# A change to a kernel

A Trainium2 kernel in raw Bass. Each change is traced through the code before it is run; then its result is given, and at the end why.

## The inputs

From the reference program:

~~~python
D_MODEL = 1024
BATCH = 1
SEQ = 256
DEPTH = 2
CHUNK = 64
N_EVEN = (DEPTH + 1) // 2
N_ODD = DEPTH // 2
EPS = 1e-6
NEG_INF = -1e30
HEAD_DIM = 64
A_HEADS = 8
A_KV_HEADS = 2
A_GROUP = A_HEADS // A_KV_HEADS
A_WINDOW = 128
A_WIN_CHUNKS = A_WINDOW // CHUNK
B_HEADS = 8
B_LEFT_CHUNKS = 8
B_MAX_REL = 256
A_Q_W = A_HEADS * HEAD_DIM
A_KV_W = A_KV_HEADS * HEAD_DIM
B_W = B_HEADS * HEAD_DIM
IN_W = A_Q_W + 2 * A_KV_W + 3 * B_W
IN_SPLITS = [A_Q_W, A_Q_W + A_KV_W, A_Q_W + 2 * A_KV_W, A_Q_W + 2 * A_KV_W + B_W, A_Q_W + 2 * A_KV_W + 2 * B_W]
MIX_W = A_Q_W + B_W
C_HEADS = 16
C_Q_LORA = 384
C_KV_LORA = 256
C_NOPE = 64
C_ROPE = 32
C_QK = C_NOPE + C_ROPE
C_V = 64
ROPE_THETA = 10000.0
Q_BLOCK = 128
D_FF = 2816
N_EXPERTS = 8
TOP_K = 2
EXPERT_FF = 3584
kernel_name = "hybrid_chunk_causal_swa_u2_mla_moe"
~~~

The reference program's inputs, by name, type and shape:

~~~text
x: float32 [1, 256, 1024]
ev_attn_norm: float32 [1, 1024]
ev_w_in: float32 [1, 1024, 2304]
ev_a_q_norm: float32 [1, 64]
ev_a_k_norm: float32 [1, 64]
ev_a_sinks: float32 [1, 8]
ev_b_q_norm: float32 [1, 64]
ev_b_k_norm: float32 [1, 64]
ev_b_rel_bias: float32 [1, 8, 513]
ev_w_out: float32 [1, 1024, 1024]
ev_ffn_norm: float32 [1, 1024]
ev_w_gate: float32 [1, 1024, 2816]
ev_w_up: float32 [1, 1024, 2816]
ev_w_down: float32 [1, 2816, 1024]
od_attn_norm: float32 [1, 1024]
od_w_dq: float32 [1, 1024, 384]
od_q_a_norm: float32 [1, 384]
od_w_uq: float32 [1, 384, 1536]
od_w_dkv: float32 [1, 1024, 288]
od_kv_a_norm: float32 [1, 256]
od_w_ukv: float32 [1, 256, 2048]
od_q_norm: float32 [1, 96]
od_k_norm: float32 [1, 96]
od_w_o: float32 [1, 1024, 1024]
od_ffn_norm: float32 [1, 1024]
od_router: float32 [1, 1024, 8]
od_e_gate: float32 [1, 8, 1024, 3584]
od_e_up: float32 [1, 8, 1024, 3584]
od_e_down: float32 [1, 8, 3584, 1024]
~~~

## The kernel

This version passes the check below. Parts that the changes do not touch are left out, as marked.

~~~python
from contextlib import ExitStack
import numpy as np
import concourse.bass as bass
from concourse import mybir
ALU = mybir.AluOpType
ACT = mybir.ActivationFunctionType
AX = mybir.AxisListType
F32 = mybir.dt.float32
F32R = mybir.dt.float32r
I32 = mybir.dt.int32
U32 = mybir.dt.uint32
P = 128
# ... lines 13 to 20 left out
HD = 64
# ... lines 22 to 37 left out
RING = 7
PIECE = KD * NW
# ... lines 40 to 48 left out
E_RING = 8
E_PIECE = RING * PIECE // E_RING
E_KIND = 8
E_PIECES = 3 * E_KIND
E_UNITS = E_PIECE // NW
# ... lines 54 to 122 left out
    def add(stage, src, nk, n, place, kind="", c=0):
# ... lines 124 to 149 left out
    for j, (stage, src, nk, n) in enumerate(small):
# ... lines 151 to 162 left out
    k, d = divmod(u - 2 * E_KIND * E_UNITS, 2)
    return "down", k, d
def quarter_order():
    order = list(range(3 * E_KIND * E_UNITS // 2))
    for first in (21, 49):
        order[first:first + 7] = [first + i for i in (0, 3, 4, 1, 5, 2, 6)]
    return order
E_ORDER = quarter_order()
def units_at(n):
    return [2 * E_ORDER[n] + m for m in range(2)]
def piece_at(n):
    return max(units_at(n)) // E_UNITS
def new_piece(n):
    return n == 0 or piece_at(n) > max(piece_at(m) for m in range(n))
def last_use(i):
    return max(n for n in range(len(E_ORDER)) for u in units_at(n) if u // E_UNITS == i)
def ended_banks(kind, n):
    i0 = 0 if kind == "gate" else E_KIND
    uses = lambda b: [m for m in range(len(E_ORDER)) for u in units_at(m)
                      if u % E_UNITS == b and i0 <= u // E_UNITS < i0 + E_KIND]
    return [b for b in range(E_UNITS) if max(uses(b)) == n]
def ended_by(kind, n):
    return sum(len(ended_banks(kind, m)) for m in range(n + 1))
def place_of(q):
    return E_PLACES[q % len(E_PLACES)]
def same_place_before(q):
    return max(r for r in range(q - len(E_PLACES), q) if place_of(r) == place_of(q))
def trunk(nc, a, out):
    x_in, const = a["x"], a["const"]
    weights = {"w_in": a["ev_w_in"], "w_out": a["ev_w_out"], "w_gate": a["ev_w_gate"], "w_up": a["ev_w_up"],
               "w_down": a["ev_w_down"], "w_dq": a["od_w_dq"], "w_uq": a["od_w_uq"], "w_dkv": a["od_w_dkv"],
               "w_ukv": a["od_w_ukv"], "w_o": a["od_w_o"]}
    pieces, quarters = plan(weights)
    NQ = len(quarters)
    EQ = E_PIECES * E_UNITS // 2
    uses = [0] * RING
    uses[0] = -1
    for p in pieces:
        p["turn"] = uses[p["place"]]
        uses[p["place"]] += 1
    stage_pieces = lambda s: [n for n, p in enumerate(pieces) if p["stage"] == s]
    with ExitStack() as ctx:
        def sb(name, shape, dt=F32):
            return ctx.enter_context(nc.sbuf_tensor(name, shape, dt))
# ... lines 207 to 212 stand in the diff
        xres = flat[:, 0:TB * D].rearrange("p (t d) -> p t d", t=TB)
        h = sb("h", [P, TB, D])
        hT_hi = sb("hT_hi", [P, KD, SEQ], F32R)
        hT_lo = sb("hT_lo", [P, KD, SEQ], F32R)
        aT_hi = sb("aT_hi", [P, 5, SEQ], F32R)
        aT_lo = sb("aT_lo", [P, 5, SEQ], F32R)
        gs = flat[:, TB * D:TB * D + TB * NW].rearrange("p (t n) -> p t n", t=TB)
        act_t = sb("act_t", [P, TB, NW])
        y = flat[:, TB * D + TB * NW:]
        cst = sb("cst", [P, C_ALL])
        ones = sb("ones", [P, P])
        g_cols = sb("g_cols", [P, G_ALL])
        gq = sb("gq", [P, C_QK])
        gk = sb("gk", [P, C_QK])
        sinks = sb("sinks", [P, A_HEADS])
        sinks_neg = sb("sinks_neg", [P, A_HEADS])
        steep = sb("steep", [P, A_HEADS])
        eps = sb("eps", [P, 1])
        ss = sb("ss", [P, 68])
        rt = sb("rt", [P, 68])
        rinv = sb("rinv", [P, 68])
        nmax = sb("nmax", [P, 2, 4])
        mx = sb("mx", [P, 2, 2])
        esum = sb("esum", [P, 2, 4])
        den = sb("den", [P, 2, 2])
        kr = sb("kr", [P, TB, C_ROPE])
        ident = cst[:, C_ID:C_ID + P]
        NORM = 66
        scratch = ring[:, 5:7, :].rearrange("p a b -> p (a b)")
        proj = scratch[:, 0:TB * IN_W].rearrange("p (t n) -> p t n", t=TB)
        kv = scratch[:, 0:4096].rearrange("p (t n) -> p t n", t=TB)
        qc = scratch[:, 4096:7168].rearrange("p (t n) -> p t n", t=TB)
        kbuf = scratch[:, 7168:7168 + KBUFS * TB * C_QK].rearrange("p (b t n) -> p b t n", b=KBUFS, t=TB)
        hf = h[:, :, :].rearrange("p t n -> p (t n)")
        gsf = flat[:, TB * D:TB * D + TB * NW]
        g_rows = gsf[0:G_ALL, 0:P]
        acf = act_t[:, :, :].rearrange("p t n -> p (t n)")
        qkT = hf[:, 0:1024].rearrange("p (b n) -> p b n", b=2)
        qT0 = hf[:, 0:512].rearrange("p (b n) -> p b n", b=2)
        kT0 = hf[:, 512:1024].rearrange("p (b n) -> p b n", b=2)
        sq_q = hf[:, 0:1024].rearrange("p (t n) -> p t n", t=TB)
        sq_k = hf[:, 1024:1280].rearrange("p (t n) -> p t n", t=TB)
        sq_b = {1: hf[:, 1280:1792], 2: ring[:, 2, 0:1024], 3: ring[:, 2, 1024:1536]}
        b_cols = {1: (B_Q, 2 * NW), 2: (2 * NW, 3 * NW), 3: (3 * NW, B_V)}
        sc = [hf[:, 1024:1024 + LANES], hf[:, 1024 + LANES:1024 + 2 * LANES], acf[:, 0:LANES]]
        pn = gsf[:, 0:2 * LANES].rearrange("p (b n) -> p b n", b=2)
        pT = [y[:, 0:LANES], y[:, LANES:2 * LANES], acf[:, LANES:2 * LANES]]
        turned_k = acf[:, 0:TB * C_ROPE].rearrange("p (t n) -> p t n", t=TB)
        turned_q = acf.rearrange("p (t h n) -> p t h n", t=TB, h=C_HEADS)
        key_squares = [hf[:, 1536:2048], acf[:, 0:512], gsf[:, 0:512], hf[:, 1024:1536]]
        def q_squares(t, j):
            c0, c1 = (g * C_QK for g in Q_GROUPS[j])
            if t == 0:
                return hf[:, c0:c1]
            return gsf[:, c0:c1] if j < 2 else y[:, 0:c1 - c0]
        def rope_heads(t, g0, g1):
            return (qc[:, t, :].rearrange("p (h n) -> p h n", n=C_QK)[:, g0:g1, C_NOPE:], turned_q[:, t, g0:g1],
                    rope_q[:, t, :])
        rope_q, rope_k = (y[:, c:c + 2 * TB * C_ROPE].rearrange("p (t n) -> p t n", t=TB)
                          for c in (TB * Q_LORA, TB * Q_LORA + 2 * TB * C_ROPE))
        bias0 = scratch[:, 4608:4608 + B_HEADS * P].rearrange("p (h n) -> p h n", h=B_HEADS)
        bias1 = scratch[:, 5632:5632 + 2 * B_HEADS * P].rearrange("p (h n) -> p h n", h=B_HEADS)
        lat = y[:, 0:TB * Q_LORA].rearrange("p (t n) -> p t n", t=TB)
        lkv = gsf[:, 0:TB * (KV_LORA + C_ROPE)].rearrange("p (t n) -> p t n", t=TB)
# ... lines 277 to 282 stand in the diff
        lo_ready = sem("lo_ready")
        quarter_used = sem("quarter_used")
        x_loaded = [sem("x_loaded_0"), sem("x_loaded_1")]
        consts_loaded = sem("consts_loaded")
        tables_loaded = sem("tables_loaded")
        rows_loaded = sem("rows_loaded")
        steep_set = sem("steep_set")
        gains_loaded = sem("gains_loaded")
        ones_set = sem("ones_set")
        eps_set = sem("eps_set")
        gains_turned = sem("gains_turned")
        gain_cols_ready = sem("gain_cols_ready")
        act_step = sem("act_step")
        dve_step = sem("dve_step")
        norm_sqrt = sem("norm_sqrt")
        rinv_ready = sem("rinv_ready")
        h_ready = sem("h_ready")
        first_hot = sem("first_hot")
        weighed = sem("weighed")
        hT_turned = sem("hT_turned")
        hT_hi_ready = sem("hT_hi_ready")
        hT_lo_ready = sem("hT_lo_ready")
        copied_act = sem("copied_act")
        copied_dve = sem("copied_dve")
        x_added = sem("x_added")
        squared = sem("squared")
        head_ss = sem("head_ss")
        query_summed = sem("query_summed")
        head_sqrt = sem("head_sqrt")
        head_rinv = sem("head_rinv")
        queries_ready = sem("queries_ready")
        steep_rinv = sem("steep_rinv")
        q_scaled = sem("q_scaled")
        ropes_set = sem("ropes_set")
        dve_rinv = sem("dve_rinv")
        pool_step = sem("pool_step")
        normed_pool = sem("normed_pool")
        braw_loaded = sem("braw_loaded")
        bias_ready = sem("bias_ready")
        k_ready = sem("k_ready")
        qk_turned = sem("qk_turned")
        qkT_ready = sem("qkT_ready")
        scored = sem("scored")
        score_taken = sem("score_taken")
# ... lines 327 to 372 left out
        def o_place(dst, g):
            m = g % HEADS0
            r = 64 * (m % 2)
            return dst[r:r + 64, m // 2, :]
# ... lines 377 to 391 left out
        def in_copy(i, t):
            n = lin[i]["n"]
            dst, src = dest["in"](t, i, n), bank[4 + 2 * (i % 2) + t][:, 0:n]
            if i == 0:
                dst = dst.rearrange("p (g two d) -> p two g d", two=2, d=HD)
                src = src.rearrange("p (two g d) -> p two g d", two=2, d=HD)
            return dst, src
# ... lines 399 to 423 left out
        route = sb("route", [P, 16, TB * N_EXP])
        pos_t = sb("pos_t", [P, TB, SLOTS + 1])
        gate_t = sb("gate_t", [P, TB, SLOTS + 1])
        cnt = sb("cnt", [P, 8, N_EXP])
        ids_f = sb("ids_f", [P, SLOTS + 2])
        ids = sb("ids", [1, SLOTS + 2], I32)
        cur = sb("cur", [P, TB])
        pick_t = sb("pick_t", [P, TB, 3])
        idx_t = sb("idx_t", [P, 3], U32)
        idx_next, idx_cur, zero_u = (idx_t[:, i:i + 1] for i in range(3))
        gates = sb("gates", [P, 7])
# ... lines 435 to 453 left out
        spread = ones[:, :].rearrange("p (t j e) -> p t j e", t=TB, j=N_EXP)
        out_halves = out[0].rearrange("s (b d) -> (s b) d", b=2)
        router = y[:, 0:KD * N_EXP]
        logitsT = y[0:N_EXP, NW:NW + SEQ]
        logits_done = sem("logits_done")
        logits_copied = sem("logits_copied")
        spare_ready = sem("spare_ready")
        mask_ready = sem("mask_ready")
        counted = sem("counted")
        route_ready = sem("route_ready")
        gain_row_loaded = sem("gain_row_loaded")
        cur_ready = sem("cur_ready")
        slot_ready = sem("slot_ready")
        e_hi = sem("e_hi")
        e_lo = sem("e_lo")
        e_silu = sem("e_silu")
        e_hidden = sem("e_hidden")
        e_turned = sem("e_turned")
        e_aT_hi = sem("e_aT_hi")
        e_aT_lo = sem("e_aT_lo")
        e_once = sem("e_once")
        n_rows = sem("n_rows")
        n_used = sem("n_used")
        n_silu = sem("n_silu")
        n_block = sem("n_block")
        n_hidden = sem("n_hidden")
        n_turned = sem("n_turned")
        n_actT_ready = sem("n_actT_ready")
        sorted_ready = sem("sorted_ready")
        x_stored = sem("x_stored")
        placed = sem("placed")
        idx_ready = sem("idx_ready")
        idx_taken = sem("idx_taken")
        gate_taken = sem("gate_taken")
        rows_turned = sem("rows_turned")
        y_ready = sem("y_ready")
        scattered = sem("scattered")
        FACTOR = {"in": (NORM, rinv_ready, 1), "dq": (NORM, rinv_ready, 3), "dkv": (NORM, rinv_ready, 3),
                  "uq": (2, lat_rinv, 1), "ukv": (64, lat_rinv, 2)}
        HEAD_SUMS0 = 5
        SPLIT_FIRST = {1: "ffn", 2: "dq"}
        ROW_ENDS = [pieces[stage_pieces(s)[-1]]["q1"] - 1 for s in ("out", "ffn")]
        X_ADDS = {0: 0, 1: 4, 2: 8, 3: 12}
# ... lines 497 to 502 stand in the diff
        def upto(s, each, more):
            loop, fixed = s
            return each * fixed + more if loop is None else loop * each + (each * fixed + more)
        def opening(s):
# ... lines 507 to 512 stand in the diff
        @block.sync
        def _(sp):
            def load_rows(which):
                if which == "bias":
                    for dst, keys in ((bias0, P), (bias1, 2 * P)):
                        src = bass.AP(a["ev_b_rel_bias"].tensor, MAX_REL + 1 - P,
                                      [[1, P], [2 * MAX_REL + 1, B_HEADS], [1, keys]])
                        sp.dma_start(dst, src).then_inc(braw_loaded, 16)
                else:
                    sp.dma_start(sinks[:, :], a["ev_a_sinks"].to_broadcast([P, A_HEADS])).then_inc(rows_loaded, 16)
                    sp.dma_start(gq[:, :], a["od_q_norm"].to_broadcast([P, C_QK])).then_inc(rows_loaded, 16)
                    sp.dma_start(gk[:, :], a["od_k_norm"].to_broadcast([P, C_QK])).then_inc(rows_loaded, 16)
            sp.dma_start(cst[:, 0:C_TRI], const[:, 0:C_TRI]).then_inc(consts_loaded, 16)
            for half in range(2):
                cols = slice(half * NW, (half + 1) * NW)
                sp.dma_start(xres[:, :, cols], x_in[0].rearrange("(t p) d -> p t d", p=P)[:, :, cols])\
                  .then_inc(x_loaded[half], 16)
                for j in (2 * half, 2 * half + 1):
                    sp.dma_start(ring[:, 0, j * QUARTER:(j + 1) * QUARTER].rearrange("p (k n) -> p k n", k=2),
                                 pieces[0]["src"][:, 2 * j:2 * j + 2, :]).then_inc(first_arrived[j], 16)
            for n, p in enumerate(pieces):
                if n == 0:
                    continue
                if n == 1:
                    for j in range(4):
                        sp.dma_start(ring[:, 1, j * QUARTER:(j + 1) * QUARTER].rearrange("p (k n) -> p k n", k=2),
                                     p["src"][:, 2 * j:2 * j + 2, :])\
                          .then_inc(second_arrived[j] if j < 3 else arrived[p["place"]], 16)
                    sp.dma_start(cst[:, C_TRI:], const[:, C_TRI:]).then_inc(tables_loaded, 16)
                    load_rows("bias")
                    continue
                if n == 3:
                    load_rows("gains")
                before = [m for m in range(n) if pieces[m]["place"] == p["place"]]
                if before:
                    sp.wait_ge(lo_ready, pieces[before[-1]]["q1"])
                if p["stage"] == "ffn" and p["place"] >= 5 and all(pieces[m]["stage"] != "ffn" for m in before):
                    sp.wait_ge(pv_done, HEADS0)
                if p["stage"] == "ffn" and p["place"] == 2:
# ... lines 552 to 565 stand in the diff
                    sp.wait_ge(lo_ready, max(p["q1"] for p in pieces if p["place"] in under))
                    if 5 in under or 6 in under:
# ... lines 568 to 585 stand in the diff
                    if i < E_RING:
# ... lines 587 to 593 stand in the diff
            last = over + (PAIRS - 1)
            for pair in range(PLAIN):
                load_narrow((None, pair))
                load_wide((None, pair))
            with sp.Fori(0, over + (PAIRS - 1 - PLAIN)) as u:
                load_narrow((u, PLAIN))
                load_wide((u, PLAIN))
            load_narrow((last, 0))
            sp.wait_ge(x_stored, 16)
        def lat_at(k):
            b, half = (k // 2, k % 2) if k < 3 else (2, k - 3)
            return bank[b][:, half * SEQ:(half + 1) * SEQ]
        def late_bank(k):
            return bank[(2, 3, 0, 5)[k - KD // 2]]
        def experts_pe(pe, three, turn_norm):
            def idle_matmuls(n):
                for _ in range(n):
                    pe.matmul(bank[6][:, :], aT_hi[:, 1, 0:P], aT_hi[:, 1:3, :].rearrange("p a n -> p (a n)"),
                              start=True, stop=True)
            def logits(k):
                pe.wait_ge(hT_lo_ready, 3 * KD + k + 1)
                es = slice(k * N_EXP, (k + 1) * N_EXP)
                return three(bank[4][0:N_EXP, 0:SEQ], aT_hi[:, 0, es], aT_lo[:, 0, es], hT_hi[:, k, :], hT_lo[:, k, :],
                             k == 0, k == KD - 1)
            for k in range(KD // 2):
                logits(k)
            for t in range(TB):
                pe.wait_ge(x_added, X_ADDS[3] - TB + t + 1)
                for k in range(KD // 2, KD):
                    mm = pe.transpose(late_bank(k)[:, t * P:(t + 1) * P], xres[:, t, k * P:(k + 1) * P], ident)
                    if t == TB - 1:
                        mm.then_inc(hT_turned, 1)
            idle_matmuls(3)
            for k in range(KD // 2, KD):
                mm = logits(k)
            mm.then_inc(logits_done, 1)
            pe.wait_ge(logits_copied, 1)
            for t in range(TB):
                mm = pe.transpose(bank[4][:, SEQ + t * N_EXP:SEQ + (t + 1) * N_EXP],
                                  logitsT[:, t * P:(t + 1) * P], ident[0:N_EXP, 0:N_EXP])
            mm.then_inc(logits_done, 1)
            idle_matmuls(9)
            pe.wait_ge(mask_ready, 1)
            mask = lambda t: route[:, 0, t * N_EXP:(t + 1) * N_EXP]
# ... lines 638 to 664 left out
            def quarter(s, n):
                pe.wait_ge(lo_ready, upto(s, EQ, NQ + n + 1))
# ... lines 667 to 676 left out
            def wide(s):
# ... lines 678 to 680 left out
                        half, r = divmod(4 * g + b, HALF_K)
                        at = half * HALF_K * P
                        mm = pe.transpose(bank[T_BANK[g % 2]][:, b * P:(b + 1) * P],
                                          ye_act[:, at + r:at + HALF_K * P:HALF_K], ident)
                    mm.then_inc(e_turned, 1)
                up0 = E_KIND * E_UNITS // 2
                down0 = 2 * up0
                for n in range(EQ):
                    if n in (0, 2):
                        pe.wait_ge(e_lo, upto(s, 2, n // 2 + 1))
                    if n == 3 and not opening(s):
                        pe.wait_ge(gate_taken, upto(s, 2, 1))
                    if n == up0:
                        pe.wait_ge(idx_ready, upto(s, 2, 2))
                    if up0 <= n < up0 + 4:
                        pe.wait_ge(e_silu, upto(s, E_UNITS, min(2 * (n - up0) + 1, E_UNITS - 1)))
                    if n == down0 - 1:
                        pe.wait_ge(e_silu, upto(s, E_UNITS, E_UNITS))
                        turn(0)
                    if n >= down0 and (n - down0) % 4 == 0:
                        pe.wait_ge(e_aT_lo, upto(s, 7, (n - down0) // 4 + 1))
                    quarter(s, n)
                    if n >= down0 and (n - down0) % 4 == 1 and n + 4 < EQ:
                        turn((n - down0) // 4 + 1)
                    if n == 1 and opening(s):
                        pe.wait_ge(slot_ready, 1)
                        place()
                    if n == 21:
                        pe.wait_ge(slot_ready, upto(s, 2, 2))
                        place()
                    if n == 72:
                        picked_narrow_rows()
            def narrow(s):
                def turn(g):
                    pe.wait_ge(n_hidden, upto(s, 4, 2 if g == 0 else 4))
                    first, tiles = N_TURNS[g]
                    for b in range(tiles):
                        half, r = divmod(first + b, HALF_K // 2)
                        at = half * HALF_K * P // 2
                        mm = pe.transpose(bank[N_T_BANK[g % 2]][:, b * P:(b + 1) * P],
                                          n_act[:, at + r:at + HALF_K * P // 2:HALF_K // 2], ident)
                    mm.then_inc(n_turned, 1)
                def both(dst, n, left, rights, first, final):
                    for g in range(2):
# ... lines 725 to 731 stand in the diff
                    here(i)
# ... lines 733 to 739 stand in the diff
                        if k == KD - 1 and b < 3:
                            mm.then_inc(n_block, 1)
                    mm.then_inc(n_used, 1)
                    if i == 5:
                        pe.wait_ge(slot_ready, upto(s, 2, 3))
                        place()
                turn(0)
                pe.wait_ge(n_hidden, upto(s, 4, 3))
                for k in range(2 * HALF_K):
                    i = 2 * E_KIND + (2 * k + 1) // E_UNITS
                    if k == 0 or (2 * k + 1) // E_UNITS != (2 * k - 1) // E_UNITS:
                        here(i)
                    if k % 8 == 0:
                        pe.wait_ge(n_actT_ready, upto(s, 4, k // 8 + 1))
                    left = n_actT[:, k // 2 * P + k % 2 * CAP_N:k // 2 * P + (k % 2 + 1) * CAP_N]
                    at = k * D
                    mm = both(bank[N_D_BANK], NW, left, [ring_flat[:, at + g * NW:at + (g + 1) * NW] for g in range(2)],
                              k == 0, k == 2 * HALF_K - 1)
                    if any((E_UNITS * (j + 1) - 1) // 2 == k for j in range(E_KIND)):
                        mm.then_inc(n_used, 1)
                    if k % 8 == 2 and k + 8 < 2 * HALF_K + 4:
                        turn(k // 8 + 1)
                    if k == 20:
                        picked_rows()
            pe.wait_ge(h_ready, 2)
            pe.wait_ge(first_hot, 1)
            picked_rows()
            wide((None, 0))
            pe.wait_ge(route_ready, 1)
            over = pe.value_load(ids[0:1, OVER_AT:OVER_AT + 1], min_val=0, max_val=OVER)
            last = over + (PAIRS - 1)
            for pair in range(PLAIN):
                narrow((None, pair))
                wide((None, pair + 1))
            with pe.Fori(0, over + (PAIRS - 1 - PLAIN)) as u:
                narrow((u, PLAIN))
                wide((u, PLAIN + 1))
            narrow((last, 0))
        @block.tensor
        def _(pe):
            normed = {stage_pieces(s)[0]: n for n, s in enumerate(("in", "ffn", "dq"))}
            def three(dst, hi, lo, whi, wlo, first, final):
                pe.matmul(dst, hi, whi, start=first, stop=False)
                pe.matmul(dst, lo, whi, start=False, stop=False)
                return pe.matmul(dst, hi, wlo, start=False, stop=final)
            def product(q, dst, s_hi, s_lo, ks=None):
                n, k0, kn = quarters[q]
                p = pieces[n]
                pe.wait_ge(lo_ready, q + 1)
                if n in normed:
                    pe.wait_ge(hT_lo_ready, KD * normed[n] + k0 + kn)
                for k in ks or range(k0, k0 + kn):
                    for o in range(0, p["n"], NW):
                        for t in range(TB):
                            m = min(NW, p["n"] - o)
                            at = (k - k0) * p["n"] + o
                            mm = three(dst(t, o // NW)[:, 0:m], s_hi(k, t), s_lo(k, t),
# ... lines 797 to 800 left out
                if ks is None or k0 + kn - 1 in ks:
# ... lines 802 to 874 left out
            def heads0():
                def turn(u, dst):
                    for t in range(TB):
                        mm = pe.transpose(dst[:, t * P:(t + 1) * P], q_pair(u, t), ident)
                    if turns_k(u):
                        for t in range(TB):
                            mm = pe.transpose(dst[:, SEQ + t * P:SEQ + (t + 1) * P], k_pair(u, t), ident)
# ... lines 882 to 985 left out
            def ffn():
# ... lines 987 to 996 left out
                for n in stage_pieces("ffn"):
# ... lines 998 to 1008 left out
                    for q in range(p["q0"], p["q1"]):
# ... lines 1010 to 1014 left out
                        if turns_after(p, q) is not None:
# ... lines 1016 to 1052 left out
        def experts_act(act, link):
# ... lines 1054 to 1063 left out
            def high(k):
                late = k >= KD // 2
                act.wait_ge(hT_turned, 4 * 3 + (k - 1 if late else k // 2 + 1))
                src = late_bank(k)[:, 0:SEQ] if late else bank[2 + k // 2][:, (k % 2) * SEQ:(k % 2 + 1) * SEQ]
                act.activation(hT_hi[:, k, :], src, ACT.Copy,
                               scale=g_cols[:, G_FWD[3] + k:G_FWD[3] + k + 1]).then_inc(hT_hi_ready, 1)
            def first_split(q):
                if new_piece(q):
                    act.wait_ge(e_arrived[piece_at(q)], 16)
                act.wait_ge(quarter_used, NQ - (NQ - 1 - q) % SPLITS)
                act.activation(e_hi_at[q], eights(e_quarter(q)), ACT.Copy)\
                   .then_inc(hi_ready, 1)
            link(half_squares(0, 0))
            act.activation(ss[:, 2:2 + TB], ss[:, 0:TB], ACT.Identity, bias=eps[:, 0:1], scale=1.0 / D)
            for k in range(KD // 2):
                if k % 2 == 0:
                    act.wait_ge(quarter_used, first_o + O_ORDER.index((1, k)) + 1)
                high(k)
            for q in range(AHEAD - 2):
                first_split(q)
            for k in range(KD // 2, KD):
                high(k)
            link(half_squares(1, NORM))
            for t in range(TB):
                o = act.activation(rt[:, NORM + t:NORM + t + 1], ss[:, NORM + t:NORM + t + 1], ACT.Sqrt,
                                   bias=ss[:, 2 + t:3 + t], scale=1.0 / D)
            o.then_inc(norm_sqrt, 1)
            act.activation(rt[:, 0:1], eps[:, 0:1], ACT.Exp)
            for q in range(AHEAD - 2, AHEAD):
                first_split(q)
            act.wait_ge(mask_ready, 1)
            act.wait_ge(rinv_ready, 4)
            for t in range(TB):
                o = act.activation(route[:, 13, t:t + 1], route[:, 12, t:t + 1], ACT.Exp,
                                   scale=rinv[:, NORM + t:NORM + t + 1])
            o.then_inc(e_once, 1)
            def take_gathered(first):
                for m in range(2):
                    act.wait_ge(rows_turned, first + m)
                    act.activation(hT_hi[:, 4 * m:4 * m + 4, 0:CAP],
                                   bank[1 + 2 * m][:, :].rearrange("p (a n) -> p a n", a=4), ACT.Copy)\
                       .then_inc(e_hi, 1)
            act.activation(rt[:, 1:2], eps[:, 0:1], ACT.Silu)
            take_gathered(1)
# ... lines 1108 to 1114 stand in the diff
                act.wait_ge(y_ready, upto(s, 2, slot + 1))
                act.wait_ge(idx_ready, upto(s, 2, slot + 2))
                act.activation(cur_pair, next_pair, ACT.Copy).then_inc(gate_taken, 1)
            def wide(s):
                def turned(g):
                    act.wait_ge(e_turned, upto(s, 7, g + 1))
                    act.activation(eT_hi[:, g % 2 * NW:(g % 2 + 1) * NW], bank[T_BANK[g % 2]][:, :], ACT.Copy)\
                       .then_inc(e_aT_hi, 1)
                down0 = E_KIND * E_UNITS
                for n in range(EQ):
                    if n + AHEAD < EQ:
                        split(s, n + AHEAD)
                    if n == 4 and opening(s):
                        act.wait_ge(idx_ready, 1)
                        act.activation(cur_pair, next_pair, ACT.Copy).then_inc(gate_taken, 1)
                    ended = ended_banks("gate", n)
                    if ended:
                        act.wait_ge(quarter_used, upto(s, EQ, NQ + n + 1))
                        act.wait_ge(x_stored, 16)
                        act.wait_ge(idx_taken, upto(s, 2, 1))
                    for b in ended:
                        act.activation(ye_act[:, b * NW:(b + 1) * NW], bank[G_BANK[b]][:, :], ACT.Silu, scale=rinv_cur)\
                           .then_inc(e_silu, 1)
                    if n == down0 - 2:
                        turned(0)
                    if n >= down0 and (n - down0) % 4 == 1 and n + 4 < EQ:
                        turned((n - down0) // 4 + 1)
                    if n == 73:
                        act.wait_ge(rows_turned, upto(s, 4, 4))
                        act.activation(n_rowsT, bank[0][:, :].rearrange("p (a n) -> p a n", a=4), ACT.Copy)\
                           .then_inc(n_rows, 1)
                act.wait_ge(quarter_used, upto(s, EQ, NQ + EQ))
                act.wait_ge(gate_taken, upto(s, 2, 1))
                act.wait_ge(idx_taken, upto(s, 2, 1))
                for half in range(2):
                    o = act.activation(ye[:, half * NW:(half + 1) * NW], bank[D_BANK[half]][:, :], ACT.Copy,
                                       scale=gate_cur)
                o.then_inc(y_ready, 1)
                next_pair_taken(s, 0)
            def narrow(s, after):
                act.wait_ge(gate_taken, upto(s, 2, 2))
                act.wait_ge(idx_taken, upto(s, 2, 2))
                for b, (at, n) in enumerate(N_BLOCKS):
                    if b < 3:
                        act.wait_ge(n_block, upto(s, 6, b + 1))
                    else:
                        act.wait_ge(n_used, upto(s, E_PIECES, E_KIND))
# ... lines 1162 to 1170 left out
                act.wait_ge(n_used, upto(s, E_PIECES, E_PIECES))
# ... lines 1172 to 1190 left out
        def _(act):
# ... lines 1192 to 1197 left out
            def split_to(q1):
                while split[0] < min(q1, NQ):
# ... lines 1200 to 1204 left out
                    elif n == 1 and q - p["q0"] < 3:
                        act.wait_ge(second_arrived[q - p["q0"]], 16)
                    elif n == 1:
                        act.wait_ge(arrived[p["place"]], 16)
                    elif k0 == 0:
# ... lines 1210 to 1250 left out
            def projection(stage, then=None):
                for i, c in stage_lin(stage):
# ... lines 1253 to 1264 left out
                    if then is not None:
                        then(c["j"], lin[i])
            def in_evict(i):
                act.wait_ge(quarter_used, pieces[i]["q1"])
                act.wait_ge(rinv_ready, 1)
                dst, src = in_copy(i, 0)
                act.activation(dst, src, ACT.Copy, scale=rinv[:, NORM:NORM + 1]).then_inc(copied_act, 1)
            def squares(i):
# ... lines 1273 to 1281 left out
                if i == 2:
                    act.wait_ge(lo_ready, pieces[2]["q1"])
# ... lines 1284 to 1388 left out
            def ffn():
                for n in stage_pieces("ffn"):
                    p = pieces[n]
                    c = p["c"]
                    for q in range(p["q0"], p["q1"]):
                        split_to(q + LEAD)
                        if turns_after(p, q) is not None:
# ... lines 1396 to 1525 left out
        def experts_dve(dve, projection, split_to, link):
# ... lines 1527 to 1534 left out
            def first_split(q):
                dve.wait_ge(hi_ready, NQ + q + 1)
                dve.tensor_tensor(e_lo_at[q], eights(e_quarter(q)),
                                  e_hi_at[q].bitcast(F32), ALU.subtract).then_inc(lo_ready, 1)
# ... lines 1539 to 1634 left out
            def split(s, n):
                dve.wait_ge(hi_ready, upto(s, EQ, NQ + n + 1))
                dve.tensor_tensor(e_lo_at[place_of(n)], eights(e_quarter(n)), e_hi_at[place_of(n)].bitcast(F32),
                                  ALU.subtract).then_inc(lo_ready, 1)
# ... lines 1639 to 1647 left out
            def wide(s):
# ... lines 1649 to 1654 left out
                for n in range(EQ):
# ... lines 1656 to 1669 left out
                    if n == 2 and opening(s):
# ... lines 1671 to 1686 left out
            def narrow(s, after):
# ... lines 1688 to 1695 left out
                for b, (at, n) in enumerate(N_BLOCKS):
                    if b < 3:
                        dve.wait_ge(n_block, upto(s, 6, b + 4))
                    else:
                        dve.wait_ge(n_used, upto(s, E_PIECES, 2 * E_KIND))
# ... lines 1701 to 1719 left out
        def _(dve):
# ... lines 1721 to 1730 left out
            def split_to(q1):
                while split[0] < min(q1, NQ):
# ... lines 1733 to 1738 left out
                    dve.tensor_tensor(w_lo[:, q % SPLITS, 0:m], ring[:, p["place"], at:at + m],
                                      w_hi[:, q % SPLITS, 0:m].bitcast(F32), ALU.subtract).then_inc(lo_ready, 1)
# ... lines 1741 to 1763 left out
            def projection(stage, then=None):
                for i, c in stage_lin(stage):
# ... lines 1766 to 1769 left out
                    if not c["add"]:
# ... lines 1771 to 1777 left out
                        if then is not None:
                            then(c["j"])
                    else:
# ... lines 1781 to 1783 left out
                        if then is not None:
                            then(c["j"])
            def in_evict(i):
                dve.wait_ge(quarter_used, pieces[i]["q1"])
                dst, src = in_copy(i, 1)
                dve.tensor_scalar(dst, src, rinv[:, NORM + 1:NORM + 2], None, ALU.mult).then_inc(copied_dve, 1)
# ... lines 1790 to 1950 left out
            def ffn():
                for n in stage_pieces("ffn"):
                    p = pieces[n]
                    c = p["c"]
                    for q in range(p["q0"], p["q1"]):
                        split_to(q + LEAD)
                        if turns_after(p, q) is not None:
# ... lines 1958 to 2085 left out
        def _(pool):
# ... lines 2087 to 2119 left out
            def row_sum(dst, src, tmp):
                link(pool.tensor_tensor(tmp[:, :, 0:4], src[:, :, 0:4], src[:, :, 4:8], ALU.add))
                link(pool.tensor_tensor(tmp[:, :, 4:6], tmp[:, :, 0:2], tmp[:, :, 2:4], ALU.add))
                return pool.tensor_tensor(dst.unsqueeze(2), tmp[:, :, 4:5], tmp[:, :, 5:6], ALU.add)
# ... lines 2124 to 2171 left out
            def by_slot(dst, src, nt):
# ... lines 2173 to 2179 left out
                return pool.tensor_tensor(dst.unsqueeze(3), v[:, :, :, 0:1], v[:, :, :, 1:2], ALU.add)
# ... lines 2181 to 2189 left out
            for e in range(1, N_EXP):
                link(pool.tensor_tensor(cnt[:, 2, e:e + 1], cnt[:, 2, e - 1:e], cnt[:, 1, e - 1:e], ALU.add))
            for o in range(OVER):
                slot = N_EXP + 2 * o
                pool.tensor_copy(pos_t[:, :, slot + 1:slot + 2], cst[:, C_TOK:C_TOK + TB].unsqueeze(2))
                link(pool.tensor_scalar(cnt[:, 3, :], cnt[:, 2, :], float(o), None, ALU.is_equal))
                link(pool.tensor_tensor(cnt[:, 3, :], cnt[:, 3, :], cnt[:, 1, :], ALU.mult))
                pick = cnt[:, 3, :].unsqueeze(1).to_broadcast([P, TB, N_EXP])
                link(pool.tensor_tensor(R(9), R(1), pick, ALU.mult))
                link(row_sum(pos_t[:, :, slot], R(9), R(3)))
                link(pool.tensor_scalar(pos_t[:, :, slot], pos_t[:, :, slot], -1.0, None, ALU.add))
                link(pool.tensor_tensor(R(9), R(6), pick, ALU.mult))
                link(row_sum(gate_t[:, :, slot], R(9), R(3)))
                link(pool.tensor_tensor(cnt[:, 3, :], cnt[:, 3, :], cst[:, C_IOTA:C_IOTA + N_EXP], ALU.mult))
                link(row_sum(ids_f[:, slot:slot + 1], cnt[:, 3:4, :], cnt[:, 0:1, :]))
            pool.tensor_copy(ids[0:1, 0:SLOTS], ids_f[0:1, 0:SLOTS]).then_inc(spare_ready, 1)
            over = pool.value_load(ids[0:1, OVER_AT:OVER_AT + 1], min_val=0, max_val=OVER)
            pool.wait_ge(x_stored, 16)
            def results(s, slot, to, rows):
                pool.wait_ge(y_ready, upto(s, 2, slot + 1))
                pool.tensor_tensor(seen_y, g_cols[:, 0:1], g_cols[:, 0:1], ALU.add)
                pool.indirect_dma_start(to, bass.IndirectOffsetOnAxis(ap=idx_cur, axis=0), rows, None,
                                        bounds_check=to.shape[0] - 1, oob_is_err=False, compute_op=ALU.add)\
                    .then_inc(scattered, 16)
                pool.wait_ge(idx_ready, upto(s, 2, slot + 2))
                pool.wait_ge(scattered, upto(s, 32, 16 * (slot + 1)))
                pool.tensor_tensor(idx_cur, idx_next, zero_u, ALU.add).then_inc(idx_taken, 1)
            def wide(s):
                results(s, 0, out[0], ye)
            def narrow(s):
                results(s, 1, out_halves, ye[:, 0:NW])
            last = over + (PAIRS - 1)
            wide((None, 0))
            for pair in range(PLAIN):
                narrow((None, pair))
                wide((None, pair + 1))
            with pool.Fori(0, over + (PAIRS - 1 - PLAIN)) as u:
                narrow((u, PLAIN))
                wide((u, PLAIN + 1))
            narrow((last, 0))
    return
_INS = ["x", "ev_w_in", "ev_a_sinks", "ev_b_rel_bias", "ev_w_out", "ev_w_gate", "ev_w_up", "ev_w_down", "od_w_dq",
        "od_w_uq", "od_w_dkv", "od_w_ukv", "od_q_norm", "od_k_norm", "od_w_o", "od_ffn_norm", "od_router",
        "od_e_gate", "od_e_up", "od_e_down"]
# ... lines 2234 to 2240 stand in the diff
    given["gains"] = gain_rows(inputs)
    for name, v in given.items():
        arrays[f"in_{name}_dram"] = v
        args[name] = nc.dram_tensor(f"in_{name}_dram", v.shape, mybir.dt.from_np(v.dtype), kind="ExternalInput").ap()
    out = nc.dram_tensor("out_0_dram", (1, SEQ, D), F32, kind="ExternalOutput").ap()
    trunk(nc, args, out)
    r = _run(nc, [arrays], core_ids=[0])
    return r.results[0]["out_0_dram"]
~~~

## The check

Each version is built for the chip and then run in the instruction-level simulator with its race detector on. The run must end, and the outputs must be finite and agree with the reference within bounds. A version can fail by a data race, a semaphore race, a deadlock, NaN or inf, wrong values, a read of memory that it has not written, or a refusal by the build. The simulator fills memory that was never written with NaN and refuses most reads of bytes that still belong to an earlier tile.

## Change 1, to the kernel above

~~~diff
--- before.py
+++ after.py
@@ -207,6 +207,7 @@
         def sem(name):
             return ctx.enter_context(nc.semaphore(name))
         ring = sb("ring", [P, RING, PIECE])
+        beside = sb("beside", [P, E_PIECE])
         w_hi = sb("w_hi", [P, SPLITS, QUARTER], F32R)
         w_lo = sb("w_lo", [P, SPLITS, QUARTER], F32R)
         flat = sb("flat", [P, 2 * TB * D])
@@ -277,6 +278,7 @@
         bank = [ctx.enter_context(nc.psum_tensor(f"bank{i}", [P, NW], F32)) for i in range(8)]
         arrived = [sem(f"arrived{i}") for i in range(RING)]
         e_arrived = [sem(f"e_arrived{i}") for i in range(E_RING)]
+        beside_arrived = sem("beside_arrived")
         first_arrived = [sem(f"first_arrived{j}") for j in range(4)]
         second_arrived = [sem(f"second_arrived{j}") for j in range(3)]
         hi_ready = sem("hi_ready")
@@ -497,6 +499,8 @@
         TURNS = 16 * E_PIECES // E_RING
         def e_ring(i):
             return ring_flat[:, i % E_RING * E_PIECE:(i % E_RING + 1) * E_PIECE]
+        def is_beside(s, i):
+            return s[0] is None and s[1] == 0 and i == 0
         def e_quarter(n):
             at = E_ORDER[n] * QUARTER % (E_RING * E_PIECE)
             return ring_flat[:, at:at + QUARTER]
@@ -507,6 +511,8 @@
             return s[0] is None and s[1] == 0
         def piece_arrived(i):
             return 16 * (i // E_RING + 1)
+        def put_beside(i):
+            return 16 if i % E_RING == 0 else 0
         def split_of_piece(i):
             return NQ + last_use(i) + 1
         block = ctx.enter_context(nc.Block())
@@ -552,14 +558,14 @@
                     sp.wait_ge(head_ss, HEAD_SUMS0)
                 dst = ring[:, p["place"], 0:p["nk"] * p["n"]].rearrange("p (k n) -> p k n", k=p["nk"])
                 sp.dma_start(dst, p["src"]).then_inc(arrived[p["place"]], 16)
-            def load(e, i):
+            def load(e, i, dst, signal):
                 kind, j = ("gate", "up", "down")[i // E_KIND], i % E_KIND
                 if kind == "down":
                     src = a["od_e_down"][0, bass.ds(e, 1), :, :].rearrange("o (h p r) n -> p (o h) (r n)", h=2, p=P)
                     src = src[:, j // 4, j % 4 * E_PIECE:(j % 4 + 1) * E_PIECE]
                 else:
                     src = a["od_e_" + kind][0, bass.ds(e, 1), j * P:(j + 1) * P, :].rearrange("o p n -> p (o n)")
-                sp.dma_start(e_ring(i), src).then_inc(e_arrived[i % E_RING], 16)
+                sp.dma_start(dst, src).then_inc(signal, 16)
             for i in range(E_PIECES):
                 if i < E_RING:
                     under = {i * E_PIECE // PIECE, ((i + 1) * E_PIECE - 1) // PIECE}
@@ -568,18 +574,23 @@
                         sp.wait_ge(pv_done, HEADS)
                 else:
                     sp.wait_ge(lo_ready, split_of_piece(i - E_RING))
-                load(0, i)
+                load(0, i, e_ring(i), e_arrived[i % E_RING])
                 if i == E_RING - 1:
                     sp.wait_ge(x_added, X_ADDS[3])
                     sp.dma_start(out[0].rearrange("(t p) d -> p t d", p=P), xres[:, :, :]).then_inc(x_stored, 16)
             def load_narrow(s):
                 e = sp.value_load(ids[0:1, bass.ds(upto(s, 2, 1), 1)], min_val=0, max_val=N_EXP - 1)
                 for i in range(E_PIECES):
+                    if is_beside(s, i):
+                        load(e, i, beside[:, :], beside_arrived)
+                        continue
                     if i < E_RING:
                         sp.wait_ge(lo_ready, upto(s, EQ, split_of_piece(E_PIECES - E_RING + i)))
+                    elif is_beside(s, i - E_RING):
+                        sp.wait_ge(lo_ready, split_of_piece(E_PIECES - E_RING))
                     else:
                         sp.wait_ge(n_used, upto(s, E_PIECES, i - E_RING + 1))
-                    load(e, i)
+                    load(e, i, e_ring(i), e_arrived[i % E_RING])
             def load_wide(s):
                 e = sp.value_load(ids[0:1, bass.ds(upto(s, 2, 2), 1)], min_val=0, max_val=N_EXP - 1)
                 for i in range(E_PIECES):
@@ -587,7 +598,7 @@
                         sp.wait_ge(n_used, upto(s, E_PIECES, E_PIECES - E_RING + i + 1))
                     else:
                         sp.wait_ge(lo_ready, upto(s, EQ, EQ + split_of_piece(i - E_RING)))
-                    load(e, i)
+                    load(e, i, e_ring(i), e_arrived[i % E_RING])
             sp.wait_ge(route_ready, 1)
             over = sp.value_load(ids[0:1, OVER_AT:OVER_AT + 1], min_val=0, max_val=OVER)
             sp.wait_ge(spare_ready, 1)
@@ -725,7 +736,10 @@
                         mm = pe.matmul(dst[g * CAP_N:(g + 1) * CAP_N, 0:n], left, rights[g], start=first, stop=final)
                     return mm
                 def here(i):
-                    pe.wait_ge(e_arrived[i % E_RING], upto(s, 2 * TURNS, TURNS + piece_arrived(i)))
+                    if is_beside(s, i):
+                        pe.wait_ge(beside_arrived, 16)
+                    else:
+                        pe.wait_ge(e_arrived[i % E_RING], upto(s, 2 * TURNS, TURNS + piece_arrived(i) - put_beside(i)))
                 pe.wait_ge(n_rows, upto(s, 1, 1))
                 for i in range(2 * E_KIND):
                     up, k = divmod(i, E_KIND)
@@ -733,7 +747,8 @@
                     if i == E_KIND:
                         pe.wait_ge(y_ready, upto(s, 2, 1))
                         pe.wait_ge(idx_ready, upto(s, 2, 3))
-                    w = e_ring(i).rearrange("p (m g) -> p g m", g=2)
+                    held = beside[:, :] if is_beside(s, i) else e_ring(i)
+                    w = held.rearrange("p (m g) -> p g m", g=2)
                     left = n_rowsT[:, k % 4, k // 4 * CAP_N:(k // 4 + 1) * CAP_N]
                     for b, (at, n) in enumerate(N_BLOCKS):
                         mm = both(bank[4 * up + b], n, left, [w[:, g, at:at + n] for g in range(2)], k == 0, k == KD - 1)
@@ -1108,7 +1123,8 @@
             def split(s, n):
                 i = piece_at(n)
                 if new_piece(n):
-                    act.wait_ge(e_arrived[i % E_RING], upto(s, 2 * TURNS, piece_arrived(i)))
+                    missing = 0 if opening(s) else put_beside(i)
+                    act.wait_ge(e_arrived[i % E_RING], upto(s, 2 * TURNS, piece_arrived(i) - missing))
                 act.wait_ge(quarter_used, upto(s, EQ, NQ + same_place_before(n) + 1))
                 act.activation(e_hi_at[place_of(n)], eights(e_quarter(n)), ACT.Copy).then_inc(hi_ready, 1)
             def next_pair_taken(s, slot):
@@ -2234,7 +2250,7 @@
 def kernel(**inputs):
     import concourse.bacc as _bacc
     from concourse.bass_utils import run_bass_kernel_spmd as _run
-    nc = _bacc.Bacc("TRN2", target_bir_lowering=False, num_devices=1)
+    nc = _bacc.Bacc("TRN2", target_bir_lowering=False, num_devices=1, dynamic_dma_scratch_size=2048)
     arrays, args = {}, {}
     given = {name: np.ascontiguousarray(inputs[name]) for name in _INS}
     given["const"] = constants()
~~~

### Trace

1. Hunks in order.
 - Allocation: `beside`, SBUF [128, E_PIECE] F32, placed after `ring`.
 - New semaphore `beside_arrived`.
 - New helper `is_beside(s, i)`.
 - New helper `put_beside(i)`, 16 when `i % E_RING == 0`.
 - `load` takes a destination and a signal. The first-expert loop passes `e_ring(i), e_arrived[i % E_RING]`.
 - `load_narrow`: piece 0 of the first narrow expert goes to `beside`, and piece 8 gets a new wait.
 - `load_wide`: explicit arguments only.
 - PE `here(i)`: waits on `beside_arrived`, or on `e_arrived` with a lowered count.
 - PE operand `held`.
 - ACT `split`: lowered count unless `opening(s)`.
 - `Bacc(...)`: `dynamic_dma_scratch_size=2048`.

2. Constants. Eight k-blocks of 512 make PIECE 4096. `E_PIECE = RING * PIECE // E_RING` = 7*4096/8 = 3584. E_PIECES is 24, E_UNITS is 7, EQ is 24*7/2 = 84, and `TURNS = 16 * E_PIECES // E_RING` is 48. A slot receives three pieces per expert, 48 counts.

3. Space. `beside` adds 3584*4 = 14336 bytes per partition. The scratch default is 16 KiB in the Trainium skill's SBUF page; 16384 - 2048 = 14336 is released. The growth is offset exactly, so a layout that fitted still fits, provided the setting is what governs the carveout. 14336 is a multiple of 32, so later tensors keep their relative alignment.

4. Is 2048 bytes of scratch enough? Its printed user is `pool.indirect_dma_start(to, ..., rows, ...)` on GpSimd, which the Trainium skill's DMA page calls software generated, with descriptor rings in that carveout. The SP loads are hardware generated and do not use it. One scatter has at most 128 rows: 8 rows per SDMA engine, plus a completion. Counted the coarse way, 2048/16 is 128 descriptors in one partition's line. Pool waits `scattered` at `16 * (slot + 1)` before the next scatter, so only one is outstanding. The debugging page warns that overflowing this carveout hangs, but states no minimum, and any Pool DMA in left-out lines is unseen. No printed line overflows it; a residual risk remains here.

5. Counts on `e_arrived[0]`, by hand. The first wide expert loads pieces 0, 8, 16: values 16, 32, 48. The first narrow, s = (None, 0), sends piece 0 to `beside`, piece 8 brings 64, piece 16 brings 80. PE waits `TURNS + piece_arrived(i) - put_beside(i)`: i = 8 gives 48+32-16 = 64, and i = 16 gives 48+48-16 = 80. Both agree.
 Second wide, s = (None, 1): pieces give 96, 112, 128. ACT waits 96 + 16 - 16 = 96, then 112 and 128.
 Next narrow, pair 1: pieces give 144, 160, 176; PE waits 96 + 48 + 16 - 16 = 144, and so on. Inside `Fori` each trip adds 96 on both sides, so the 16 shortfall persists uniformly, and the last narrow `(last, 0)` inherits it.

6. Slots 1 to 7. `put_beside` is 0 there, for example i = 9: `e_arrived[1]` awaits 48+32 = 80, after values 48 and 64. The count is unchanged and matches.

7. Could the opening wide be reached with the lowered count? `missing = 0 if opening(s)`, and `opening` is true for (None, 0). `first_split` waits for 16 on its own. For piece 16 in that expert ACT waits 48, reached exactly by its own load. A split of the following wide expert, issued from ACT's left-out narrow lines, receives `after`; how it is passed there is not shown, but it is not the opening one by PE's matching structure `wide((None, pair + 1))`.

8. Does `is_beside` ever fail to fire while the count is lowered? Loader and PE both call the narrow with `(None, pair)` for `pair in range(PLAIN)`. If PLAIN were 0, the shortfall would never be created and waits would pass early. The definition of PLAIN is left out. Its loop and the `PLAIN + 1` offsets exist to peel pairs, consistent with at least one peeled pair; no printed line fixes the value.

9. Overwriting ring slot 0. The narrow loader previously put piece 0 there after the wide expert's piece 16 was split. Now piece 8 is first in that slot, and waits `sp.wait_ge(lo_ready, split_of_piece(E_PIECES - E_RING))`, piece 16. Units 112 to 118 lie in quarters 56 to 59, outside the reordered ranges, so its last use is n = 59 and the wait is NQ + 60. DVE raises `lo_ready` after reading the quarter and after `hi_ready`, which ACT raised after its own read. Both readers are finished. Piece 16 of the narrow then waits `n_used` at 9: eight pieces, then the one in slot 0. PE raises `n_used` even for the piece in `beside`, so the index is preserved. The next wide piece 0 waits `n_used` 17, after narrow piece 16.

10. Can the reordered SP queue block itself? SP issues piece 0 to `beside` with no wait, then piece 1 waits for piece 17's split (n = 62), up to piece 7 waiting for piece 23 (NQ + 84). Piece 8's wait for NQ + 60 is already met then. PE, ACT and DVE finish the wide expert without any narrow piece, so these waits resolve. PE consumes pieces 0 to 7 while SP waits `n_used` 2 for piece 9, which piece 1 releases. No cycle.

11. Writing and reading `beside`. One DMA writes all 3584 columns of 128 partitions, and no printed line reads it earlier. PE waits `pe.wait_ge(beside_arrived, 16)`; full 16 is the skill's condition for landed data. The sole increment is that DMA's and the sole wait is 16, so different increments cannot meet it. It is never rewritten, so no later write conflicts with PE.

12. The expert index used in the early load. `value_load(ids[...])` stands before it as before, following `sp.wait_ge(spare_ready, 1)`. Pool attaches `spare_ready` to the `tensor_copy` that fills `ids[0:1, 0:SLOTS]`. Ordered.

13. Operand legality. Hardware DMA cannot cast, and expert pieces load into `e_ring` on SP from the same source tensors, so `ring_flat` shares their dtype; DVE's subtraction uses it as F32. `beside` is F32 as well. `held.rearrange("p (m g) -> p g m", g=2)` gives [128, 2, 1792] in either case, starts at partition 0, and has the same step of two. PE banks, `start` flags and left operands are untouched. For i = 0 only the source address differs; for i = 16 and up `ring_flat` is read directly, and those pieces still land in slots 0 to 7.

14. Semaphore sharing between in-flight DMAs. On `e_arrived[0]`, narrow piece 8 is issued after piece 16's split, hence after ACT observed 48; narrow piece 16 is issued after PE used piece 8, hence after 64 was observed. At no time are two loads of that semaphore in flight together, so a partial count cannot satisfy a wait.

15. Weighing. Every printed count agrees, and space balances. The riskiest new access is piece 8's write into ring slot 0, closed by the `lo_ready` wait on `split_of_piece(E_PIECES - E_RING)`. Remaining doubt lies in the smaller scratch for Pool's scatters and the unseen PLAIN. The forecast is that the version will pass.

Verdict before the run: it passes the check (chance of passing: 82 in 100).

### Result

The version passed the check. It also gave the right result on a Trainium2 chip.

## Why change 1 passed

A near version failed with a semaphore race:

~~~text
SemaphoreRace: SP (I-213) increments semaphore 107:e_arrived0 from 48 to 64 and is not ordered after Activation (I-8465)'s wait for it >= 48, which can be met by SP (I-174) (incremented it to 48) and also by this update: on hardware the wait may pass after either.
~~~

From that version to this one (the hunks that bear on the fault; 3 others are left out):

~~~diff
--- before.py
+++ after.py
@@ -279,4 +279,5 @@
         arrived = [sem(f"arrived{i}") for i in range(RING)]
         e_arrived = [sem(f"e_arrived{i}") for i in range(E_RING)]
+        beside_arrived = sem("beside_arrived")
         first_arrived = [sem(f"first_arrived{j}") for j in range(4)]
         second_arrived = [sem(f"second_arrived{j}") for j in range(3)]
@@ -511,4 +512,6 @@
         def piece_arrived(i):
             return 16 * (i // E_RING + 1)
+        def put_beside(i):
+            return 16 if i % E_RING == 0 else 0
         def split_of_piece(i):
             return NQ + last_use(i) + 1
@@ -563,5 +566,5 @@
                 else:
                     src = a["od_e_" + kind][0, bass.ds(e, 1), j * P:(j + 1) * P, :].rearrange("o p n -> p (o n)")
-                sp.dma_start(dst, src).then_inc(e_arrived[i % E_RING], 16)
+                sp.dma_start(dst, src).then_inc(signal, 16)
             for i in range(E_PIECES):
                 if i < E_RING:
@@ -580,5 +583,5 @@
                 for i in range(E_PIECES):
                     if is_beside(s, i):
-                        load(e, i, beside[:, :])
+                        load(e, i, beside[:, :], beside_arrived)
                         continue
                     if i < E_RING:
@@ -586,8 +589,7 @@
                     elif is_beside(s, i - E_RING):
                         sp.wait_ge(lo_ready, split_of_piece(E_PIECES - E_RING))
-                        sp.wait_ge(e_arrived[0], TURNS + 16)
                     else:
                         sp.wait_ge(n_used, upto(s, E_PIECES, i - E_RING + 1))
-                    load(e, i, e_ring(i))
+                    load(e, i, e_ring(i), e_arrived[i % E_RING])
             def load_wide(s):
                 e = sp.value_load(ids[0:1, bass.ds(upto(s, 2, 2), 1)], min_val=0, max_val=N_EXP - 1)
@@ -735,5 +737,8 @@
                     return mm
                 def here(i):
-                    pe.wait_ge(e_arrived[i % E_RING], upto(s, 2 * TURNS, TURNS + piece_arrived(i)))
+                    if is_beside(s, i):
+                        pe.wait_ge(beside_arrived, 16)
+                    else:
+                        pe.wait_ge(e_arrived[i % E_RING], upto(s, 2 * TURNS, TURNS + piece_arrived(i) - put_beside(i)))
                 pe.wait_ge(n_rows, upto(s, 1, 1))
                 for i in range(2 * E_KIND):
@@ -1119,5 +1124,6 @@
                 i = piece_at(n)
                 if new_piece(n):
-                    act.wait_ge(e_arrived[i % E_RING], upto(s, 2 * TURNS, piece_arrived(i)))
+                    missing = 0 if opening(s) else put_beside(i)
+                    act.wait_ge(e_arrived[i % E_RING], upto(s, 2 * TURNS, piece_arrived(i) - missing))
                 act.wait_ge(quarter_used, upto(s, EQ, NQ + same_place_before(n) + 1))
                 act.activation(e_hi_at[place_of(n)], eights(e_quarter(n)), ACT.Copy).then_inc(hi_ready, 1)
~~~

The easiest place to break was the wait in ACT's `split` for wide piece 16, which needs `e_arrived[0]` at 48. In the near version the load into `beside` also ended in `.then_inc(e_arrived[i % E_RING], 16)`, and SP issued it with no wait on that split or on the arrival of piece 16. The message names `e_arrived0` going from 48 to 64 by SP (I-213), unordered after Activation (I-8465)'s wait for 48. I-213 is likely that load and I-8465 likely the piece 16 wait; the message prints no source line.

Now that load carries `beside_arrived`, whose only wait is `pe.wait_ge(beside_arrived, 16)`. The step from 48 to 64 moves to narrow piece 8, which SP issues after `sp.wait_ge(lo_ready, split_of_piece(E_PIECES - E_RING))`. DVE raises that count only after `hi_ready`, which ACT raises after its wait for 48, so the order holds. The near version's `sp.wait_ge(e_arrived[0], TURNS + 16)` held back piece 8 but not the load before it.

The lowered counts match: PE waits 64 and 80, and the next wide expert 96, 112 and 128. The rule is in the message: a wait must not be meetable by a later increment that is ordered neither after the wait nor after the increments that the wait counted. The Trainium skill's DMA page gives the chip side: two DMAs in flight on one semaphore can fill a count early.

The trace in hindsight. Step 14 decided it, with steps 5 and 9: piece 8 is issued "after ACT observed 48", so no two loads share `e_arrived[0]` in flight, and step 11 shows `beside_arrived` has one increment and one wait. Recounted: 64 and 80 for PE, 144 for pair 1, NQ + 60 for piece 16, 14336 bytes on both sides of the space sum. Steps 7 and 8 rested on left-out lines, namely how `after` is passed and the value of PLAIN. Step 4 left open whether 2048 bytes of scratch suffice. The pass and the correct chip result settle that scratch for this run, and make a PLAIN of at least one likely.

To carry over. When one DMA of a counted stream is sent to another buffer and issued earlier, check that its increment leaves the old semaphore or, for every wait it could meet, is ordered after that wait or after the increments that the wait counts. Then recount each later wait on that semaphore, in loops too.
